# A change to a kernel

A Trainium2 kernel in raw Bass. Each change is traced through the code before it is run; then its result is given, and at the end why.

## The inputs

From the reference program:

~~~python
D_MODEL = 1024
BATCH = 1
SEQ = 256
DEPTH = 2
DEC_BATCH = 8
DEC_SEQ = 4
PAST_LEN = 2048
PAGE_SIZE = 128
MIX_WIDTH = D_MODEL
CONV_WIDTH = MIX_WIDTH // 2
CONV_K = 3
DN_HEADS = 4
DN_HEAD_DIM = (MIX_WIDTH - CONV_WIDTH) // DN_HEADS
DN_WIDTH = DN_HEADS * DN_HEAD_DIM
DN_CONV_K = 4
DN_CHUNK = 64
D_FF = 2816
N_EXPERTS = 8
TOP_K = 2
D_EXPERT = D_FF // 2
N_DENSE = (DEPTH + 1) // 2
N_MOE = DEPTH // 2
DEEPNORM_ALPHA = (2.0 * DEPTH) ** 0.25
DEEPNORM_BETA = (8.0 * DEPTH) ** -0.25
LN_EPS = 1e-5
RMS_EPS = 1e-6
OFF_CB = 0
OFF_CC = OFF_CB + CONV_WIDTH
OFF_CH = OFF_CC + CONV_WIDTH
OFF_QKV = OFF_CH + CONV_WIDTH
OFF_Z = OFF_QKV + 3 * DN_WIDTH
OFF_BETA = OFF_Z + DN_WIDTH
OFF_A = OFF_BETA + DN_HEADS
P_TOTAL = OFF_A + DN_HEADS
kernel_name = 'hymba_conv_gdn_deepnorm_adaln_step'
F32 = jnp.float32
_drawn_inputs = setup_inputs
def setup_inputs(seed: int = 0) -> dict:
    key = jax.random.key(seed)
    ks = jax.random.split(key, 32)
    nrm = jax.random.normal
    d = D_MODEL
    dt = jnp.exp(jax.random.uniform(ks[10], (DEPTH, DN_HEADS), F32, np.log(1e-3), np.log(1e-1)))
    return {
        'x_prompt': nrm(ks[0], (BATCH, SEQ, d), F32),
        'x_sample': nrm(ks[1], (DEC_BATCH, DEC_SEQ, d), F32),
        'state_conv': nrm(ks[2], (DEPTH, DEC_BATCH, CONV_K - 1, CONV_WIDTH), F32),
        'state_dn_conv': nrm(ks[3], (DEPTH, DEC_BATCH, DN_CONV_K - 1, 3 * DN_WIDTH), F32),
        'state_dn': 0.1 * nrm(ks[4], (DEPTH, DEC_BATCH, DN_HEADS, DN_HEAD_DIM, DN_HEAD_DIM), F32),
        'c_prompt': nrm(ks[5], (BATCH, d), F32),
        'c_sample': nrm(ks[6], (DEC_BATCH, d), F32),
        'w_in': nrm(ks[7], (DEPTH, d, P_TOTAL), F32) * d ** -0.5,
        'conv_w': nrm(ks[8], (DEPTH, CONV_K, CONV_WIDTH), F32) * CONV_K ** -0.5,
        'dn_conv_w': nrm(ks[9], (DEPTH, DN_CONV_K, 3 * DN_WIDTH), F32) * DN_CONV_K ** -0.5,
        'a_log': jnp.log(jax.random.uniform(ks[11], (DEPTH, DN_HEADS), F32, 1.0, 16.0)),
        'dt_bias': dt + jnp.log(-jnp.expm1(-dt)),
        'dn_norm_w': 1.0 + 0.02 * nrm(ks[12], (DEPTH, DN_HEAD_DIM), F32),
        'w_out': nrm(ks[13], (DEPTH, MIX_WIDTH, d), F32) * MIX_WIDTH ** -0.5 * DEEPNORM_BETA,
        'w_ada': nrm(ks[14], (DEPTH, d, 6 * d), F32) * d ** -0.5 * 0.2,
        'b_ada': 0.02 * nrm(ks[15], (DEPTH, 6 * d), F32),
        'ln_g': 1.0 + 0.02 * nrm(ks[16], (DEPTH, 2, d), F32),
        'ln_b': 0.02 * nrm(ks[17], (DEPTH, 2, d), F32),
        'w_ff_gate': nrm(ks[18], (N_DENSE, d, D_FF), F32) * d ** -0.5,
        'w_ff_up': nrm(ks[19], (N_DENSE, d, D_FF), F32) * d ** -0.5,
        'w_ff_down': nrm(ks[20], (N_DENSE, D_FF, d), F32) * D_FF ** -0.5 * DEEPNORM_BETA,
        'w_router': nrm(ks[21], (N_MOE, d, N_EXPERTS), F32) * d ** -0.5,
        'b_router': 0.01 * nrm(ks[22], (N_MOE, N_EXPERTS), F32),
        'w_exp_gate': nrm(ks[23], (N_MOE, N_EXPERTS, d, D_EXPERT), F32) * d ** -0.5,
        'w_exp_up': nrm(ks[24], (N_MOE, N_EXPERTS, d, D_EXPERT), F32) * d ** -0.5,
        'w_exp_down': nrm(ks[25], (N_MOE, N_EXPERTS, D_EXPERT, d), F32) * D_EXPERT ** -0.5 * DEEPNORM_BETA,
    }
def setup_inputs(seed=0):
    import zlib
    import numpy as np
    out = dict(_drawn_inputs(seed))
    spreads = {}
    factors = {'dn_norm_w': 7.359, 'b_router': 4.078}
    for name, (base, spread) in spreads.items():
        noise = np.random.default_rng([zlib.crc32(name.encode()), seed]).standard_normal(out[name].shape)
        drawn = base * np.exp(spread * noise) if base else spread * noise
        out[name] = jnp.asarray(drawn.astype(out[name].dtype))
    for name, factor in factors.items():
        out[name] = (out[name] * factor).astype(out[name].dtype)
    return out
~~~

## The kernel

This version passes the check below. Parts that the changes do not touch are left out, as marked.

~~~python
from contextlib import ExitStack
import concourse.bass as bass
from concourse import mybir
F32 = mybir.dt.float32
F32R = mybir.dt.float32r
ALU = mybir.AluOpType
ACT = mybir.ActivationFunctionType
AX_X = mybir.AxisListType.X
P = 128
D = 1024
KT = D // P
NP_ = 256
# ... lines 13 to 15 left out
N = NP_ + NS
DEPTH = 2
# ... lines 18 to 29 left out
NE = 8
DX = FF // 2
XT = DX // P
# ... lines 33 to 42 left out
W_IN = [('k', 8), ('k', 9), ('q', 6), ('q', 7), ('v', 10), ('v', 11),
# ... lines 44 to 49 left out
UNIT = 32
MOVING = 2 * N // UNIT - 1
NSLOT = (NE + MOVING) * UNIT
TT = 96
NTT = N // TT
SETS = 7
PER = P // UNIT
# ... lines 57 to 65 left out
ACT_COPIES = list(range(1, 14, 2))
POOL_COPIES = [8, 14]
DVE_COPIES = [j for j in range(MOVING) if j not in ACT_COPIES + POOL_COPIES]
def width(s):
    return WIDTH[XS[s][1]] if XS[s][0] != 'down' else 512
def set_of(j):
    return NE // PER + j // PER
def order(s):
    return [0, 1, 6, 2, 3, 4, 5] if s == NX - 1 else list(range(SETS))
def set_done(s, t):
    return SETS * s + order(s).index(t) + 1
# ... lines 77 to 83 stand in the diff
for _x in range(6):
    AT7[DOWN0 + 3 + _x // 3, 2 * (_x % 3)] = ('rest', _x % 3, _x // 3)
for _h in range(2):
    for _x in range(2):
        AT7[(DOWN0 + 5, DOWN1 + 6)[_h], 2 * _x] = ('gate', _h, _x)
for _c in range(3):
    AT7[DOWN1 + 2 + _c, 0] = ('out', _c)
IN7 = [('iota',)] + [AT7[_at] for _at in sorted(AT7)]
UG_CUT = (0, NSLOT // 2, NSLOT)
NUG = 2 * KT
ROWS = [min(P, N - c * P) for c in range(3)]
# ... lines 95 to 341 left out
        elif s[0] in ('pt', 'wo') and s[3] == 0:
# ... lines 343 to 417 left out
def rep(ap, at, n):
    a = ap.unsqueeze(at)
    shape = list(a.shape)
    shape[at] = n
    return a.broadcast_to(shape)
def program(nc, ins, outs, steps=None):
    steps = STEPS if steps is None else steps
    with ExitStack() as ctx:
# ... lines 426 to 428 left out
        def S(name):
            if name not in sems:
                sems[name] = ctx.enter_context(nc.semaphore(name))
            return sems[name]
        bank = [ctx.enter_context(nc.psum_tensor(f"bank{i}", [P, 512], F32)) for i in range(8)]
        full = [S(f"bank_full{i}") for i in range(8)]
        read = [S(f"bank_read{i}") for i in range(8)]
# ... lines 436 to 450 left out
        ident = sb("ident", [P, P])
        ones = sb("ones", [P, P])
        tri = sb("tri", [P, P])
# ... lines 454 to 476 left out
        base = nc.sbuf_base
        base = (base + 63) // 64 * 64
# ... lines 479 to 547 left out
        X = nc.alloc_sbuf_tensor_at("X", [P, NU, P], F32, offset=hi_at)
# ... lines 549 to 578 left out
        def at_m(name, off, shape, dt=F32):
            n = 1
            for x in shape[1:]:
                n *= x
            assert mask_at + 4 * (off + n) <= limit, (name, mask_at + 4 * (off + n) - limit)
            return nc.alloc_sbuf_tensor_at(name, shape, dt, offset=mask_at + 4 * off)
# ... lines 585 to 590 left out
        SGX = nc.alloc_sbuf_tensor_at("SGX", [P, SETS - 1, 512], F32, offset=uh_at)
        SGU = nc.alloc_sbuf_tensor_at("SGU", [P, P], F32, offset=uh_at + 4 * (SETS - 1) * 512)
        ZO = nc.alloc_sbuf_tensor_at("ZO", [P, 3, D], F32, offset=uh_at)
# ... lines 594 to 602 stand in the diff
        YL = at_m("YL", o + SETS * 512, [P, SETS, 512], F32R); o += 2 * SETS * 512
# ... lines 604 to 610 stand in the diff
        GSL = at_m("GSL", o, [P, SETS]); o += 8
# ... lines 612 to 617 stand in the diff
        PR = at_m("PR", o, [TT, NTT, NE]); o += NTT * NE
        EQ = at_m("EQ", o, [TT, NTT, NE]); o += NTT * NE
        SELP = at_m("SELP", o, [TT, 2 * NTT + 1, NE]); o += (2 * NTT + 1) * NE
# ... lines 621 to 626 left out
        G12 = at_m("G12", o, [TT, 2 * NTT]); o += 8
# ... lines 628 to 632 left out
        ENDS = at_m("ENDS", o, [TT, NE]); o += NE
        SHIFT = at_m("SHIFT", o, [TT, NE]); o += NE
        FIRST = at_m("FIRST", o, [TT, NE]); o += NE
# ... lines 636 to 641 stand in the diff
        def weights(s, j):
            if j < NE:
                return XW[:, s % RING, j, 0:width(s)]
# ... lines 645 to 660 left out
        def _(sp):
# ... lines 662 to 674 left out
            def step(s, i, base):
# ... lines 676 to 678 left out
                if k == 'start':
                    for c in range(3):
                        rows = min(P, N - c * P)
                        src = ins['x_prompt'][0, c * P:(c + 1) * P, :] if c < 2 else \
                            ins['x_sample'].rearrange("s t d -> (s t) d")
                        sp.dma_start(XIN[0:rows, c, :], src).then_inc(S("x_loaded"), 16)
# ... lines 685 to 750 left out
                elif k == 'moe':
                    w_of = {'gate': ins['w_exp_gate'], 'up': ins['w_exp_up'], 'down': ins['w_exp_down']}
                    for s_, (kind, c, k_) in enumerate(XS):
                        for half in range(2):
# ... lines 755 to 758 left out
                            else:
                                sp.wait_ge(S("x_set"), SETS * (s_ - RING) + 1 + half)
                                sp.wait_ge(S("act_copied"), len(ACT_COPIES) * (s_ - RING + 1))
                                sp.wait_ge(S("dve_copied"), len(DVE_COPIES) * (s_ - RING + 1))
# ... lines 763 to 766 left out
                        if s_ == RING:
                            sp.dma_start(GLB[:, 0, :], ins['ln_g'][l, 1:2, :].broadcast_to([P, D])).then_inc(S("p_loaded"), 16)
                            sp.dma_start(GLB[:, 1, :], ins['ln_b'][l, 1:2, :].broadcast_to([P, D])).then_inc(S("p_loaded"), 16)
            walk(step)
        @block.gpsimd
        def _(pool):
            count = [0]
            def then(ins_):
                count[0] += 1
                ins_.then_inc(S("pool_step"), 1)
                pool.wait_ge(S("pool_step"), count[0])
# ... lines 778 to 841 left out
            pool.wait_ge(S("o_squared"), DEPTH)
            pool.memset(WR[:, :, :], 0.0).then_inc(S("router_cleared"), 1)
            pool.wait_ge(S("units_known"), 1)
            unit = {j: pool.value_load(XID[0:1, j:j + 1], min_val=0, max_val=NE - 1) for j in POOL_COPIES}
            pool.wait_ge(S("nst_stored"), 64 * DEPTH)
            for s_ in range(NX):
                for j in POOL_COPIES:
# ... lines 849 to 852 left out
                    pool.tensor_copy(weights(s_, NE + j).unsqueeze(1),
                                     XW[:, s_ % RING, bass.ds(unit[j], 1), 0:width(s_)]).then_inc(S("pool_copied"), 1)
        @block.tensor
        def _(pe):
# ... lines 857 to 882 left out
            def spin(b, c, n):
                for _ in range(n):
                    pe.matmul(bank[b][:, c:c + P], ones[:, :], ident[:, :], start=True, stop=True)
# ... lines 886 to 916 left out
            def step(s, i, base):
# ... lines 918 to 920 left out
                if k == 'start':
                    pe.wait_ge(S("ident_made"), 1)
                    pe.wait_ge(S("x_loaded"), 48)
                    for d in range(KT):
                        for c in range(3):
                            rows = min(P, N - c * P)
# ... lines 927 to 929 left out
                elif k == 'params':
# ... lines 931 to 936 left out
                    pe.matmul(bank[1][:, 0:16], ones[0:1, :], ROW[0:1, :], start=True, stop=True).then_inc(full[1], 1)
# ... lines 938 to 1022 left out
                elif k == 'wo':
# ... lines 1024 to 1031 left out
                    elif t == 0:
                        wh = hi[half_of(x)][:, :].rearrange("p (k n) -> p k n", k=KT)
                        wl = lo[half_of(x)][:, :].rearrange("p (k n) -> p k n", k=KT)
                        for ds in [W_LOW[0:6]] + [(d,) for d in W_LOW[6:]]:
                            for y in range(2):
                                if y == 1 and ds[0] == W_LOW[0]:
                                    fill(base, 1)
                                for d in ds:
                                    if y == 0:
                                        pe.wait_ge(S("w_split"), KT * l + W_LOW.index(d) + 1)
# ... lines 1042 to 1059 left out
                elif k == 'gc':
# ... lines 1061 to 1067 left out
                    for b, u0, n_ in ((3, 0, 4), (6, 4, 4), (7, 8, 1)):
                        fill(base, b)
                        pe.matmul(bank[b][:, 0:n_ * P], ones[:, :], GU[:, u0:u0 + n_, :], start=True, stop=True).then_inc(full[b], 1)
# ... lines 1071 to 1208 left out
                elif k == 'c2':
# ... lines 1210 to 1222 left out
                    pe.matmul(bank[3][:, 0:P], WQ[:, 1, :], ident[:, :], start=False, stop=True).then_inc(full[3], 1)
# ... lines 1224 to 1314 left out
                elif k == 'moe':
                    fill(base, 7)
                    pe.matmul(bank[7][0:TT, P:2 * P], ones[:, 0:TT], tri[:, :], start=True, stop=True).then_inc(full[7], 1)
# ... lines 1318 to 1351 left out
                    pe.wait_ge(S("router_dve"), ROUTER_DVE.index("sel_made") + 1)
# ... lines 1353 to 1361 left out
                    turn_u(3)
                    for v in range(NUG):
                        d, c0, c1 = v % KT, UG_CUT[v // KT], UG_CUT[v // KT + 1]
# ... lines 1365 to 1371 stand in the diff
                            pe.wait_ge(S("onehot_made"), 2)
                        if 3 <= v < 6:
                            pe.wait_ge(S("uth_made"), 6 if v > 3 else 4)
# ... lines 1375 to 1384 left out
                    def set_waits(s_, t):
# ... lines 1386 to 1388 left out
                        else:
                            pe.wait_ge(S("act_copied"), copied(ACT_COPIES, s_, t))
                            pe.wait_ge(S("dve_copied"), copied(DVE_COPIES, s_, t))
# ... lines 1392 to 1405 left out
                    def unit_set(s_, t):
# ... lines 1407 to 1409 left out
                        for q in range(PER if t < SETS - 1 else width(s_) // P):
                            if t < SETS - 1:
                                u = PER * t + q
                                to, w_ = bank[t][UNIT * q:UNIT * q + UNIT, 0:width(s_)], weights(s_, u)
                            else:
                                u = PER * t
                                to, w_ = bank[t][UNIT * q:UNIT * q + UNIT, 0:P], weights(s_, u)[:, q * P:q * P + P]
# ... lines 1417 to 1440 stand in the diff
                        n_f = WIDTH[c] // P
                        if t == SETS - 1:
                            n_ = UNIT * n_f
                            return pe.transpose(bank[7][:, 0:n_], SGU[0:n_, :], ident[0:n_, 0:n_])
                        for f in range(n_f):
                            mm = pe.transpose(bank[7][:, f * P:f * P + P], SGX[:, t, f * P:f * P + P], ident[:, :])
# ... lines 1447 to 1451 left out
                    def gate_rows(h, x):
                        for j in range(4):
                            g_ = mod[:, l, 5 * KT + 4 * h + j, :]
# ... lines 1455 to 1466 left out
                    for s_ in range(NX):
                        for t in order(s_):
                            unit_set(s_, t)
# ... lines 1470 to 1479 stand in the diff
                                    mm = turn_x(*of)
                                elif what == 'gate':
                                    mm = gate_rows(*of)
                                else:
                                    mm = out(*of)
                                mm.then_inc(full[7], 1)
                    pe.wait_ge(read[7], base[7] + len(IN7))
# ... lines 1487 to 1494 left out
        def _(act):
# ... lines 1496 to 1523 left out
            def step(s, i, base):
# ... lines 1525 to 1527 left out
                if k == 'start':
                    act.wait_ge(S("c_loaded"), 32)
                    act.activation(CSI[:, :], CIN[:, :], ACT.Silu).then_inc(S("c_silu"), 1)
                    for d in range(1, KT, 2):
                        got(base, d)
                        act.copy(xT[:, d, :], bank[d][:, 0:N]).then_inc(read[d], 1)
# ... lines 1534 to 1537 left out
                elif k == 'ada':
                    if ada_ends(l, s[2]):
# ... lines 1540 to 1542 left out
                        act.copy(adas[:, :], bank[4][:, :]).then_inc(read[4], 1)
                elif k == 'nu':
# ... lines 1545 to 1547 left out
                    if which == 2:
                        act.wait_ge(full[7], base[7] + 1)
                        act.copy(IOTA[:, 0:P], bank[7][0:TT, P:2 * P]).then_inc(read[7], 1)
# ... lines 1551 to 1576 left out
                elif k == 'ba':
                    got(base, 7)
                    act.copy(pb[:, 0:N - NS], bank[7][:, 0:NP_])
                    act.copy(pb[:, NP_:NP_ + P].rearrange("p (h t) -> p h t", h=H), rep(bank[7][:, NP_:N], 1, H)).then_inc(read[7], 1)
# ... lines 1581 to 1626 left out
                elif k == 'pt':
                    t = s[3]
                    b = t
                    if k == 'pt':
                        what, blk_ = W_IN[s[2]]
# ... lines 1632 to 1644 left out
                        elif what == 'c':
                            got(base, b)
                            act.wait_ge(read[t], base[t])
                            act.copy(CTM[:, t, :], bank[b][:, 0:N]).then_inc(read[b], 1)
# ... lines 1649 to 1682 left out
                elif k == 'st_out':
                    q = s[2]
                    got(base, 5)
                    act.copy(NST2[:, :] if q == 2 else NST[:, q * 512:q * 512 + 512], bank[5][0:27, :]).then_inc(read[5], 1)
# ... lines 1687 to 1704 left out
                elif k == 'mt':
                    for q, b in enumerate((2, 3, 6)):
# ... lines 1707 to 1709 left out
                        act.copy(MT[:, us, :], bank[b][:, 0:w_]).then_inc(read[b], 1)
                elif k == 'wt':
# ... lines 1712 to 1715 left out
                    act.copy(WM[:, :, :, 0:NT], bank[3][:, 0:P].rearrange("p (h q t) -> p h q t", h=H, q=NSEQ)).then_inc(read[3], 1)
                elif k == 'c0':
                    got(base, 7)
                    act.copy(OT[:, :, 0:P], bank[7][:, :].rearrange("p (h t) -> p h t", h=H)).then_inc(read[7], 1)
                elif k == 'c2':
                    got(base, 7)
                    act.copy(OT[:, :, P:NP_], bank[7][:, :].rearrange("p (h t) -> p h t", h=H)).then_inc(read[7], 1)
# ... lines 1723 to 1733 left out
                elif k == 'cs_out':
                    got(base, 6)
                    act.copy(NSC[:, :], bank[6][0:18, :]).then_inc(read[6], 1)
# ... lines 1737 to 1793 left out
                elif k == 'moe':
                    act.wait_ge(S("router_pe"), ROUTER_PE.index("logits_made") + 1)
                    act.copy(pb[:, 0:N], bank[6][:, 0:N]).then_inc(S("logits_copied"), 1)
                    def ut_hi(x):
                        act.wait_ge(S("ut_full"), x + 1)
                        v = slice(x // NTT * 512, x // NTT * 512 + 512)
                        act.copy(UTH[:, x % NTT, v], bank[x][0:TT, :]).then_inc(S("uth_made"), 1)
                    for x in range(3):
                        ut_hi(x)
                    act.wait_ge(S("router_dve"), ROUTER_DVE.index("logits_shifted") + 1)
# ... lines 1804 to 1808 left out
                    act.wait_ge(S("nst_stored"), 64 * DEPTH)
                    unit = {}
                    def copy(s_, j):
                        act.copy(weights(s_, NE + j).unsqueeze(1),
                                 XW[:, s_ % RING, bass.ds(unit[j], 1), 0:width(s_)]).then_inc(S("act_copied"), 1)
                    for v in range(0, NUG, 2):
# ... lines 1815 to 1828 stand in the diff
                        kind, c, k_ = XS[s_]
                        w_ = width(s_)
                        for t in order(s_):
                            if k_ == LASTK[kind] and kind == 'gate':
                                act.wait_ge(S("x_set"), set_done(s_, t))
                                dst, src = (SGX[:, t, 0:w_], bank[t][:, 0:w_]) if t < SETS - 1 else \
                                    (SGU[0:w_ // PER, :], bank[t][0:w_ // PER, 0:P])
                                act.activation(dst, src, ACT.Silu).then_inc(S("gate_read"), 1)
# ... lines 1837 to 1842 stand in the diff
                                    act.activation(YH[:, t, :], ZT[:, :], ACT.Copy).then_inc(S("yh_made"), 1)
                            js = [j for j in ACT_COPIES if set_of(j) == t]
                            if js and s_ + 1 < NX:
# ... lines 1846 to 1848 left out
                                for j in js:
                                    copy(s_ + 1, j)
                            if (s_, t) not in AT7:
                                continue
# ... lines 1853 to 1859 stand in the diff
                                n_f = WIDTH[x] // P
                                n_ = P if y < SETS - 1 else UNIT
                                act.copy(HX[:, 4 * x:4 * x + n_f, y * P:y * P + n_],
                                         bank[7][:, 0:n_f * n_].rearrange("p (f w) -> p f w", f=n_f)).then_inc(read[7], 1)
                                act.wait_ge(read[7], base[7] + IN7.index(AT7[s_, t]) + 1)
                                act.nop().then_inc(S("h_turned"), 1)
                            elif what == 'rest':
                                read7(AT7[s_, t])
                                x, h = of
                                act.copy(ZO[0:ROWS[x], x, 512 * h:512 * h + 512], bank[7][0:ROWS[x], :]).then_inc(read[7], 1)
                            elif what == 'gate':
                                read7(AT7[s_, t])
                                n_ = (P, NS)[of[1]]
                                act.copy(GT[0:n_, of[1], :], bank[7][0:n_, :]).then_inc(read[7], 1)
                    exps()
                    for c in range(3):
# ... lines 1876 to 1878 left out
                        act.wait_ge(S("ln_rstd"), 2 * DEPTH - 1 + 2 * c + 1)
# ... lines 1880 to 1888 left out
        def _(dve):
            count = [0]
            count_u = [0]
            def then(ins_):
                count[0] += 1
                ins_.then_inc(S("dve_step"), 1)
                dve.wait_ge(S("dve_step"), count[0])
# ... lines 1896 to 1908 left out
            def centre(q):
                v = xT[:, 2 * q:2 * q + 2, :]
                dve.tensor_tensor(v, v, rep(LNM[:, :], 1, 2), ALU.subtract).then_inc(S("norm_dve"), 1)
            def make_u(U, fac, add, q, wide=True):
# ... lines 1913 to 1915 left out
                dve.tensor_tensor(v, xs, rep(fac[:, d, 1:], 3, NT), ALU.mult).then_inc(S("u_scaled"), 1)
# ... lines 1917 to 1921 left out
                dve.tensor_tensor(v, v, rep(add[:, d, 1:], 3, NT), ALU.add).then_inc(S("u_made"), 1)
# ... lines 1923 to 1933 left out
            def u_low(l, q):
                dve.wait_ge(S("uh_made"), QTR * l + q + 1)
                v = slice(2 * q, 2 * q + 2)
                dve.tensor_tensor(UL[:, v, :], U32[:, v, :], UH[:, v, :].bitcast(F32), ALU.subtract).then_inc(S("u_split"), 1)
            def w_low(l, d, x):
                dve.wait_ge(S("w_hi"), KT * l + W_HI.index(d) + 1)
                dve.tensor_tensor(WIL[:, d, :], x, WIH[:, d, :].bitcast(F32), ALU.subtract).then_inc(S("w_split"), 1)
            def low(n, m, r, b):
# ... lines 1942 to 1944 left out
                dve.tensor_tensor(lo[s_][:, 0:cols], raw[:, (n + b) % RAW, 0:cols],
                                  hi[s_][:, 0:cols].bitcast(F32), ALU.subtract).then_inc(S("lo_made"), 1)
# ... lines 1947 to 1951 left out
            def step(s, i, base):
# ... lines 1953 to 2026 left out
                elif k in ('pt', 'wo'):
# ... lines 2028 to 2045 left out
                    else:
                        what, blk_ = W_IN[s[2]]
# ... lines 2048 to 2151 left out
                elif k == 'ul':
                    dve.wait_ge(S("u_hi_made"), 2 * l + 2)
                    dve.wait_ge(full[1], TILE_FULL[l, 6, 1])
                    for h in range(2):
                        dve.tensor_tensor(UL[:, 4 * h:4 * h + 4, :], UM[:, 4 * h:4 * h + 4, :], UH2[h][:, :, :].bitcast(F32),
                                          ALU.subtract).then_inc(S("u_low_made"), 1)
                elif k == 'ts':
# ... lines 2159 to 2162 left out
                    dve.tensor_tensor(part(lo_x[slot][:, :]), part(raw[:, slot, :]), home[HOMES[j]][:, :, :].bitcast(F32),
                                      ALU.subtract).then_inc(S("tile_split"), 1)
# ... lines 2165 to 2194 left out
                elif k == 'tm':
# ... lines 2196 to 2199 left out
                    dve.tensor_tensor(TTm[:, :, :], rep(ident[:, :], 1, NU), TTm[:, :, :], ALU.subtract).then_inc(S("t_made"), 1)
# ... lines 2201 to 2204 left out
                elif k == 'Y' and s[3] == 'C':
                    got(base, 5)
                    dve.tensor_tensor(TTm[:, DEC, :], TTm[:, DEC, :], bank[5][:, 0:P], ALU.subtract).then_inc(read[5], 1)
                    dve.wait_ge(read[5], base[5] + 1)
                elif k == 'X' and s[2] < 32:
                    for b, v in diagonal(s[3]):
                        got(base, b)
                        dve.tensor_tensor(X[v, 0:DEC, v], bank[b][v, 0:32 * DEC].rearrange("p (u t) -> p u t", u=DEC),
                                          rep(lev[s[2]][v, v], 1, DEC), ALU.mult).then_inc(read[b], 1)
                    for b, _ in diagonal(s[3]):
                        dve.wait_ge(read[b], base[b] + 1)
                elif k == 'Y' and s[2] < 32:
                    for b, v in diagonal(s[3]):
                        got(base, b)
                        both = Tboth[v, :, 0:DEC, v]
                        dve.tensor_tensor(both, both, bank[b][v, :].rearrange("p (x u t) -> p x u t", x=2, u=DEC),
                                          ALU.subtract).then_inc(read[b], 1)
# ... lines 2222 to 2235 left out
                elif k == 'Y':
                    b, bt, us = GRP[s[3]]
                    n_ = len(us)
                    if s[2] >= 32:
                        for to, up, down in corners(s[2]):
# ... lines 2241 to 2247 left out
                            dve.tensor_tensor(v, v, src(up), ALU.subtract).then_inc(read[b], 1)
# ... lines 2249 to 2261 left out
                elif k == 'c1':
# ... lines 2263 to 2266 left out
                    dve.tensor_tensor(V[:, DEC, :], bank[3][:, 0:P], WQ[:, 0, :], ALU.subtract).then_inc(read[3], 1)
# ... lines 2268 to 2307 left out
                elif k == 'lnm':
                    which = 2 * l + s[2]
                    o_ = which * KT
                    g_, b_ = pT[:, 1, o_:o_ + KT], pT[:, 1, 32 + o_:32 + o_ + KT]
# ... lines 2312 to 2322 left out
                    dve.tensor_scalar(LNM[:, :], bank[6][:, 0:N], 1.0 / D, None, ALU.mult).then_inc(S("norm_dve"), 1)
# ... lines 2324 to 2329 left out
                    dve.scalar_tensor_tensor(LNR[:, :], bank[7][:, 0:N], 1.0 / D, MSQ[:, :], ALU.mult,
                                             ALU.subtract).then_inc(S("norm_dve"), 1)
# ... lines 2332 to 2334 left out
                elif k == 'nu':
                    which = 2 * l + s[2]
                    s2 = (which + 1) % 2
                    dve.wait_ge(S("norm_dve"), norm_count(NORM_DVE, which, "centre2"))
# ... lines 2339 to 2347 stand in the diff
                    U_ = UM if s2 == 0 else U32
                    def make(q):
                        dve.wait_ge(S("norm_dve"), norm_count(NORM_DVE, which, f"scale{q}"))
# ... lines 2351 to 2370 left out
                elif k == 'ffn':
                    dve.wait_ge(S("sd_stored"), 16)
                    dve.wait_ge(S("sp_stored"), 16)
                    def finish(r, c):
# ... lines 2375 to 2387 left out
                        dve.tensor_tensor(HL[:, bass.ds(j * 2, 2), :], HF[:, :, :], HH[:, bass.ds(j * 2, 2), :].bitcast(F32),
                                          ALU.subtract).then_inc(S("h_split"), 1)
# ... lines 2390 to 2419 left out
                elif k == 'moe':
# ... lines 2421 to 2430 left out
                    dve.wait_ge(S("router_pe"), ROUTER_PE.index("logits_turned") + 1)
# ... lines 2432 to 2440 left out
                    dve.tensor_tensor(PR[:, :, :], lg, rep(top, 2, NE), ALU.subtract).then_inc(S("router_dve"), 1)
# ... lines 2442 to 2445 left out
                    dve.nop().then_inc(S("router_dve"), 1)
                    def ut_lo(x):
                        dve.wait_ge(S("uth_made"), x + 1)
# ... lines 2449 to 2454 stand in the diff
                    place = bank[6][0:TT, 4 * NE:7 * NE].rearrange("p (c j) -> p c j", c=NTT)
                    then(dve.tensor_tensor(TMP8[:, :, :], rep(bank[6][0:TT, 7 * NE:8 * NE], 2, NE),
                                           rep(IOTA[:, UNIT - 1:NE * UNIT:UNIT], 1, NE), ALU.is_gt))
                    then(dve.tensor_reduce(UNITS[:, :], TMP8[:, :, :], AX_X, ALU.add))
                    then(dve.tensor_tensor(TMP8[:, :, :], rep(UNITS[:, :], 1, NE), BEFORE[:, :, :], ALU.mult))
# ... lines 2460 to 2468 left out
                    def onehot(v):
# ... lines 2470 to 2475 left out
                        op.then_inc(S("onehot_made"), 1)
                    onehot(slice(UG_CUT[0], UG_CUT[1]))
                    ut_lo(1)
                    ut_lo(2)
                    ut_lo(3)
                    ut_lo(4)
# ... lines 2482 to 2487 stand in the diff
                    then(dve.tensor_reduce(XIDF[:, :], TMPX[:, :, :], AX_X, ALU.add))
                    dve.tensor_scalar(XID[:, :], XIDF[:, :], NE - 1.0, None, ALU.min).then_inc(S("units_known"), 1)
                    def gates():
                        dve.wait_ge(S("router_exp"), 1)
                        then(dve.tensor_tensor(PR[:, :, :], PR[:, :, :], SEL[:, :, :], ALU.mult))
                        then(dve.tensor_reduce(top, PR[:, :, :], AX_X, ALU.add))
                        then(dve.reciprocal(top, top))
                        then(dve.tensor_tensor(PR[:, :, :], PR[:, :, :], rep(top, 2, NE), ALU.mult))
# ... lines 2496 to 2507 stand in the diff
                    dve.wait_ge(S("nst_stored"), 64 * DEPTH)
                    x_loaded(dve, 0, 0)
                    x_loaded(dve, 0, 1)
                    for v in range(1, NUG, 2):
# ... lines 2512 to 2521 stand in the diff
                        r_ = ROWS[c]
                        dve.tensor_tensor(ZT[0:r_, :], bank[b][0:r_, :], GT[0:r_, c // 2, :], ALU.mult).then_inc(signal, 1)
                        dve.wait_ge(signal, n_)
                        then(dve.tensor_tensor(ZO[0:r_, c, v], ZT[0:r_, :], ZO[0:r_, c, v], ALU.add))
                        return dve.bn_stats(BS[0:r_, c, h, :], ZO[0:r_, c, v])
                    for s_ in range(NX):
                        kind, c, k_ = XS[s_]
                        w_ = width(s_)
                        for t in order(s_):
# ... lines 2531 to 2536 left out
                            elif k_ == LASTK[kind] and kind == 'down':
                                if t < SETS - 1:
                                    dve.wait_ge(S("yh_made"), SETS * c + order(s_).index(t) + 1)
                                    dve.scalar_tensor_tensor(YL[:, t, :], bank[t][:, :], GSL[:, t:t + 1], YH[:, t, :].bitcast(F32),
                                                             ALU.mult, ALU.subtract).then_inc(S("yl_made"), 1)
                                else:
# ... lines 2543 to 2546 left out
                                    dve.wait_ge(S("yh_made"), SETS * c + order(s_).index(t) + 1)
                                    dve.tensor_tensor(YL[:, t, :], ZT[:, :], YH[:, t, :].bitcast(F32),
                                                      ALU.subtract).then_inc(S("yl_made"), 1)
                            js = [j for j in DVE_COPIES if set_of(j) == t]
                            if js and s_ + 1 < NX:
# ... lines 2552 to 2554 left out
                                for j in js:
                                    copy(s_ + 1, j)
# ... lines 2557 to 2570 stand in the diff
                    def centred(c):
                        rows = ROWS[c]
                        dve.wait_ge(S("y_made"), c + 1)
                        then(dve.scalar_tensor_tensor(ZO[0:rows, c, :], ZO[0:rows, c, :], MV[0:rows, c, 0:1],
                                                      GLB[0:rows, 0, :], ALU.subtract, ALU.mult))
                    def closed(c):
                        rows = ROWS[c]
                        dve.wait_ge(S("ln_rstd"), 2 * DEPTH - 1 + 2 * c + 2)
# ... lines 2579 to 2611 left out
~~~

## The check

Each version is built for the chip and then run in the instruction-level simulator with its race detector on. The run must end, and the outputs must be finite and agree with the reference within bounds. A version can fail by a data race, a semaphore race, a deadlock, NaN or inf, wrong values, a read of memory that it has not written, or a refusal by the build. The simulator fills memory that was never written with NaN and refuses most reads of bytes that still belong to an earlier tile. The race detector takes semaphore waits and drains, with what follows from them, as order. Queue order serves between TensorE's matmuls and transposes, except in the row-tile case below; on another engine it does not order a compute instruction's write after an earlier compute instruction's read, whatever the distance. It also counts as data races, when nothing orders them, two engines on one PSUM bank and 32-partition quadrant, reads included; two matmuls from different row tiles of one tiling mode into one bank and quadrant; and two Pool instructions in which different Q7 cores both read or both write the same 16 partitions, the cores being counted from each operand's start partition. A wait on an engine's compute instruction covers its earlier compute instructions. Most reads of SBUF or PSUM bytes last written under another tensor's name are refused, padding included.

## Change 1, to the kernel above

~~~diff
--- before.py
+++ after.py
@@ -77,7 +77,6 @@
 def copied(js, s, t):
     return len(js) * s + sum(set_of(j) <= t for j in js)
 AT7 = {(2, t): ('mask', t) for t in range(SETS)}
-AT7[3, 0] = ('share',)
 for _c in range(len(WIDTH)):
     for _t, _at in enumerate(((1, 0), (1, 2), (1, 4), (1, 6), (2, 1), (2, 3), (2, 5))):
         AT7[2 * KT * (_c + 1) + _at[0], _at[1]] = ('turn', _c, _t)
@@ -594,9 +593,9 @@
         GT = nc.alloc_sbuf_tensor_at("GT", [P, 2, 512], F32, offset=uh_at + 4 * 3 * D)
         UTH = at_m("UTH", 0, [TT, NTT, D], F32R)
         UTL = at_m("UTL", NTT * D, [TT, NTT, D], F32R)
-        OH = at_m("OH", 2 * NTT * D, [TT, NTT, NSLOT], F32R)
+        OH = at_m("OH", 2 * NTT * D, [TT, NTT, NSLOT + P - UNIT], F32R)
         HX = at_m("HX", 0, [P, XT, NSLOT])
-        o = XT * NSLOT
+        o = max(XT * NSLOT, 2 * NTT * D + NTT * (NSLOT + P - UNIT))
         CPU = at_m("CPU", o, [P, 512]); o += 512
         UG = at_m("UG", o, [P, KT, NSLOT])
         YH = at_m("YH", o, [P, SETS, 512], F32R)
@@ -604,7 +603,7 @@
         assert KT * NSLOT <= 2 * SETS * 512
         ST = at_m("ST", o, [P, SETS, N], F32R); o += SETS * N
         GLB = at_m("GLB", o, [P, 2, D]); o += 2 * D
-        ZT = at_m("ZT", o, [P, 512]); o += 512 + 256
+        ZT = at_m("ZT", o, [P, 512]); o += 512 + 224
         BS = at_m("BS", o, [P, 3, 2, 6]); o += 40
         MV = at_m("MV", o, [P, 3, 2]); o += 8
         RS = at_m("RS", o, [P, 3]); o += 8
@@ -612,6 +611,8 @@
         OWN = at_m("OWN", o, [P, SETS]); o += 8
         MASK4 = at_m("MASK4", o, [P, PER]); o += 8
         M2 = at_m("M2", o, [TT, NTT, 3]); o += 16
+        G3 = at_m("G3", o, [P, SETS, 3]); o += 24
+        GQ = at_m("GQ", o, [P, SETS, 6 * NTT]); o += 6 * NTT * SETS + 2
         o = max(o, (221280 - mask_at) // 4)
         IOTA = at_m("IOTA", o, [TT, NSLOT]); o += NSLOT
         IDX = at_m("IDX", o, [P, NE]); o += NE
@@ -636,6 +637,7 @@
         BEYOND = at_m("BEYOND", o, [TT, NE]); o += NE
         TMPX = at_m("TMPX", o, [TT, MOVING, NE]); o += MOVING * NE
         XIDF = at_m("XIDF", o, [TT, MOVING]); o += MOVING + 7
+        IDM = at_m("IDM", o, [TT, NTT, TT + 6], F32R); o += NTT * (TT + 6) + 6
         GSEQ = at_m("GSEQ", o, [P, KT, NS]); o += KT * NS
         XID = at_m("XID", o, [TT, MOVING], mybir.dt.int32); o += MOVING + 7
         block = ctx.enter_context(nc.Block())
@@ -1365,7 +1367,7 @@
                         if v == 0:
                             pe.wait_ge(S("uth_made"), 1)
                             pe.wait_ge(S("utl_made"), 1)
-                            spin(0, 0, 4)
+                            spin(0, 0, 30)
                             pe.wait_ge(S("uth_made"), 3)
                             pe.wait_ge(S("onehot_made"), 1)
                         elif v == KT:
@@ -1417,24 +1419,13 @@
                             mm = pe.matmul(to, x_[:, k_, UNIT * u:UNIT * u + UNIT], w_, start=(k_ == 0), stop=(k_ == LASTK[kind]))
                         mm.then_inc(S("x_set"), 1)
                     def mask(t):
+                        if t == 0:
+                            pe.wait_ge(S("share_made"), 1)
+                        else:
+                            pe.wait_ge(S("share_read"), t)
                         for c in range(NTT):
-                            if t < SETS - 1:
-                                mm = pe.transpose(bank[7][:, c * TT:c * TT + TT], OH[:, c, t * P:t * P + P].bitcast(F32), ident[0:TT, 0:TT])
-                                continue
-                            for q in range(PER):
-                                mm = pe.matmul(bank[7][UNIT * q:UNIT * q + UNIT, c * TT:c * TT + TT],
-                                               OH[:, c, t * P:t * P + UNIT].bitcast(F32), ident[0:TT, 0:TT], start=True, stop=True)
-                        return mm
-                    def share():
-                        pe.wait_ge(S("share_made"), 1)
-                        for t in range(SETS):
-                            for q in range(1 if t < SETS - 1 else PER):
-                                rows, at_ = (slice(0, P), slice(t * P, t * P + P)) if t < SETS - 1 else \
-                                    (slice(UNIT * q, UNIT * q + UNIT), slice(t * P, t * P + UNIT))
-                                for c in range(NTT):
-                                    pe.matmul(bank[7][rows, 4 * t:4 * t + 3], OH[:, c, at_].bitcast(F32), M2[:, c, :],
-                                              start=(c == 0), stop=(c == NTT - 1))
-                                mm = pe.matmul(bank[7][rows, 4 * t + 3:4 * t + 4], IOTA[0:1, at_], ones[0:1, 0:1], start=True, stop=True)
+                            mm = pe.matmul(bank[7][:, c * (TT + 6):c * (TT + 6) + TT + 6], OH[:, c, t * P:t * P + P], IDM[:, c, :],
+                                           start=True, stop=True)
                         return mm
                     def turn_h(c, t):
                         pe.wait_ge(S("up_read"), SETS * c + t + 1)
@@ -1470,10 +1461,10 @@
                             if (s_, t) in AT7:
                                 what, *of = AT7[s_, t]
                                 pe.wait_ge(read[7], base[7] + IN7.index(AT7[s_, t]))
+                                if AT7[s_, t] == ('turn', 0, 0):
+                                    pe.wait_ge(S("share_read"), SETS)
                                 if what == 'mask':
                                     mm = mask(*of)
-                                elif what == 'share':
-                                    mm = share()
                                 elif what == 'turn':
                                     mm = turn_h(*of)
                                 elif what == 'rest':
@@ -1815,14 +1806,13 @@
                         act.wait_ge(S("ug_full"), v + 1)
                         c0, c1 = UG_CUT[v // KT], UG_CUT[v // KT + 1]
                         act.copy(UG[:, v % KT, c0:c1], bank[v % 6][:, 0:c1 - c0]).then_inc(S("ug_read_act"), 1)
-                        if v == 0:
+                        if v == 2:
                             act.wait_ge(S("units_known"), 1)
-                            for j in ACT_COPIES:
-                                unit[j] = act.value_load(XID[0:1, j:j + 1], min_val=0, max_val=NE - 1)
                             x_loaded(act, 0, 0)
                             x_loaded(act, 0, 1)
-                        if v // 2 < len(ACT_COPIES):
-                            copy(0, ACT_COPIES[v // 2])
+                        for j in ACT_COPIES[v // 2 - 1:v // 2] if v else ():
+                            unit[j] = act.value_load(XID[0:1, j:j + 1], min_val=0, max_val=NE - 1)
+                            copy(0, j)
                     def read7(what):
                         act.wait_ge(full[7], base[7] + IN7.index(what) + 1)
                     for s_ in range(NX):
@@ -1837,6 +1827,7 @@
                             elif k_ == LASTK[kind] and kind == 'down':
                                 if t < SETS - 1:
                                     act.wait_ge(S("x_set"), set_done(s_, t))
+                                    act.wait_ge(S("gsl_made"), 1)
                                     act.activation(YH[:, t, :], bank[t][:, :], ACT.Copy, scale=GSL[:, t:t + 1]).then_inc(S("yh_made"), 1)
                                 else:
                                     act.wait_ge(S("spread"), c + 1)
@@ -1853,7 +1844,8 @@
                             what, *of = AT7[s_, t]
                             if what == 'mask':
                                 read7(AT7[s_, t])
-                                act.copy(ST[:, of[0], :], bank[7][:, 0:N]).then_inc(read[7], 1)
+                                act.copy(ST[:, of[0], :].rearrange("p (c w) -> p c w", c=NTT),
+                                         bank[7][:, 0:NTT * (TT + 6)].rearrange("p (c w) -> p c w", c=NTT)[:, :, 0:TT]).then_inc(read[7], 1)
                             elif what == 'turn':
                                 read7(AT7[s_, t])
                                 x, y = of
@@ -2339,9 +2331,6 @@
                     dve.wait_ge(S("ln_rstd"), which + 1)
                     if s2 == 1:
                         dve.wait_ge(S("nsc_stored"), 32 * (l + 1))
-                        if l == 1:
-                            dve.wait_ge(S("sd_stored"), 32)
-                            dve.wait_ge(S("sp_stored"), 32)
                     def scale(q):
                         v = xT[:, 2 * q:2 * q + 2, :]
                         dve.tensor_tensor(v, v, rep(LNR[:, :], 1, 2), ALU.mult).then_inc(S("norm_dve"), 1)
@@ -2449,6 +2438,8 @@
                         v = slice(x // NTT * 512, x // NTT * 512 + 512)
                         dve.tensor_tensor(UTL[:, x % NTT, v], bank[x][0:TT, :], UTH[:, x % NTT, v].bitcast(F32),
                                           ALU.subtract).then_inc(S("utl_made"), 1)
+                    dve.wait_ge(S("sd_stored"), 16 * DEPTH)
+                    dve.wait_ge(S("sp_stored"), 16 * DEPTH)
                     ut_lo(0)
                     then(dve.tensor_scalar(IOTA[:, 2 * P:4 * P], IOTA[:, 0:2 * P], float(2 * P), None, ALU.add))
                     dve.wait_ge(S("router_pe"), ROUTER_PE.index("placed") + 1)
@@ -2482,6 +2473,9 @@
                     ut_lo(5)
                     then(dve.tensor_scalar(IOTA[:, 4 * P:NSLOT], IOTA[:, 0:NSLOT - 4 * P], float(4 * P), None, ALU.add))
                     onehot(slice(UG_CUT[1], UG_CUT[2]))
+                    dve.wait_ge(S("onehot_made"), 2)
+                    dve.tensor_copy(OH[:, :, NSLOT:].rearrange("p c (q w) -> p c q w", w=UNIT),
+                                    rep(OH[:, :, NSLOT - UNIT:NSLOT].bitcast(F32), 2, PER - 1))
                     then(dve.scalar_tensor_tensor(ENDS[:, :], UNITS[:, :], float(UNIT), AHEAD[:, :], ALU.mult, ALU.add))
                     then(dve.tensor_tensor(TMPX[:, :, :], rep(ENDS[:, :], 1, MOVING),
                                            rep(IOTA[:, UNIT - 1:MOVING * UNIT:UNIT], 2, NE), ALU.is_lt))
@@ -2496,12 +2490,24 @@
                         picked(G12[:, :], PR[:, :, :])
                         dve.tensor_copy(M2[:, :, 0], S12[:, 0:NTT])
                         dve.tensor_tensor(M2[:, :, 1], G12[:, 0:NTT], G12[:, NTT:2 * NTT], ALU.subtract)
-                        dve.tensor_copy(M2[:, :, 2], G12[:, NTT:2 * NTT]).then_inc(S("share_made"), 1)
+                        then(dve.tensor_copy(M2[:, :, 2], G12[:, NTT:2 * NTT]))
+                        dve.tensor_copy(IDM[:, :, 0:TT], rep(ident[0:TT, 0:TT], 1, NTT))
+                        then(dve.tensor_copy(IDM[:, :, TT:TT + 3], M2[:, :, :]))
+                        dve.tensor_tensor(IDM[:, :, TT + 3:TT + 6], M2[:, :, :], IDM[:, :, TT:TT + 3].bitcast(F32),
+                                          ALU.subtract).then_inc(S("share_made"), 1)
                         dve.tensor_copy(GSEQ[:, :, :].rearrange("p k (s t) -> p k s t", t=NT),
                                         rep(mod[:, l, 5 * KT:6 * KT, 1:], 3, NT))
+                        then(dve.tensor_reduce(OWN[:, 0:1], tri[:, :], AX_X, ALU.add))
+                        for t in range(1, SETS - 1):
+                            dve.tensor_scalar(OWN[:, t:t + 1], OWN[:, 0:1], -1.0, t * P + P + 1.0, ALU.mult, ALU.add)
+                        for q in range(PER):
+                            op = dve.tensor_scalar(OWN[UNIT * q:UNIT * q + UNIT, SETS - 1:SETS], OWN[UNIT * q:UNIT * q + UNIT, 0:1],
+                                                   -1.0, NSLOT - UNIT + P - UNIT * q + 1.0, ALU.mult, ALU.add)
+                        then(op)
+                        dve.tensor_scalar(OWN[:, 0:1], OWN[:, 0:1], -1.0, P + 1.0, ALU.mult, ALU.add)
                         then(dve.tensor_reduce(MASK4[:, :], ident[:, :].rearrange("p (q j) -> p q j", q=PER), AX_X, ALU.add))
                     dve.wait_ge(S("units_known"), 1)
-                    unit = {j: dve.value_load(XID[0:1, j:j + 1], min_val=0, max_val=NE - 1) for j in DVE_COPIES}
+                    unit = {}
                     def copy(s_, j):
                         dve.tensor_copy(weights(s_, NE + j).unsqueeze(1),
                                         XW[:, s_ % RING, bass.ds(unit[j], 1), 0:width(s_)]).then_inc(S("dve_copied"), 1)
@@ -2512,10 +2518,10 @@
                         dve.wait_ge(S("ug_full"), v + 1)
                         c0, c1 = UG_CUT[v // KT], UG_CUT[v // KT + 1]
                         dve.tensor_copy(UG[:, v % KT, c0:c1], bank[v % 6][:, 0:c1 - c0]).then_inc(S("ug_read_dve"), 1)
-                        copy(0, DVE_COPIES[v // 2])
                         if v == 3:
                             gates()
-                    for j in DVE_COPIES[NUG // 2:]:
+                        j = DVE_COPIES[v // 2]
+                        unit[j] = dve.value_load(XID[0:1, j:j + 1], min_val=0, max_val=NE - 1)
                         copy(0, j)
                     def mixed(b, c, h, signal, n_):
                         v = slice(512 * h, 512 * h + 512)
@@ -2557,14 +2563,17 @@
                             if (s_, t) not in AT7:
                                 continue
                             what, *of = AT7[s_, t]
-                            if what == 'share':
-                                dve.wait_ge(full[7], base[7] + IN7.index(AT7[s_, t]) + 1)
-                                g_ = bank[7][:, 0:4 * SETS].rearrange("p (t x) -> p t x", x=4)
-                                dve.tensor_copy(OWN[:, :], g_[:, :, 3])
-                                then(dve.tensor_copy(GSL[:, :], g_[:, :, 2]))
-                                then(dve.tensor_tensor(OWN[:, :], OWN[:, :], g_[:, :, 0], ALU.is_equal))
-                                then(dve.tensor_tensor(OWN[:, :], OWN[:, :], g_[:, :, 1], ALU.mult))
-                                dve.tensor_tensor(GSL[:, :], GSL[:, :], OWN[:, :], ALU.add).then_inc(read[7], 1)
+                            if what == 'mask':
+                                dve.wait_ge(read[7], base[7] + IN7.index(AT7[s_, t]) + 1)
+                                dve.tensor_copy(GQ[:, t, :].rearrange("p (c x) -> p c x", c=NTT),
+                                                bank[7][:, 0:NTT * (TT + 6)].rearrange("p (c w) -> p c w", c=NTT)[:, :, TT:]).then_inc(
+                                                    S("share_read"), 1)
+                                if t == SETS - 1:
+                                    dve.wait_ge(S("share_read"), SETS)
+                                    then(dve.tensor_reduce(G3[:, :, :], GQ[:, :, :].rearrange("p t (c x) -> p t x c", x=3), AX_X, ALU.add))
+                                    then(dve.tensor_tensor(OWN[:, :], OWN[:, :], G3[:, :, 0], ALU.is_equal))
+                                    then(dve.tensor_tensor(OWN[:, :], OWN[:, :], G3[:, :, 1], ALU.mult))
+                                    dve.tensor_tensor(GSL[:, :], G3[:, :, 2], OWN[:, :], ALU.add).then_inc(S("gsl_made"), 1)
                             elif what == 'out':
                                 dve.wait_ge(full[7], base[7] + IN7.index(AT7[s_, t]) + 1)
                                 then(mixed(7, of[0], 0, read[7], base[7] + IN7.index(AT7[s_, t]) + 1))
~~~

### Trace

1. Hunks in order.
- `AT7[3, 0]` ('share') goes, so `IN7` is one shorter.
- `OH` widens to 896 columns; `o` becomes `max(8800, 8832)`; `ZT` padding goes 256 to 224; `G3`, `GQ`, `IDM` are new.
- `spin(0, 0, 30)` targets bank 0.
- PE `mask` becomes three F32R matmuls into bank 7; `share()` goes; new waits are on `share_made` and `share_read`.
- ACT loads its registers one per trip, adds a `gsl_made` wait and reads bank 7 into `ST` in strides of 102.
- DVE: the `sd_stored`/`sp_stored` waits move from 'nu' to 'moe'; it writes the `OH` tail, `IDM` and `OWN`; loads and copies are per trip; at each mask it reads bank 7 into `GQ`, then `G3` and `GSL`.

2. Constants. N=288, NTT=3, MOVING=17, NSLOT=800, SETS=7, XT=11. OH ends at 6144+3*896=8832 and CPU now starts there. Everything from CPU to ZT moves by +32 words, and the padding change restores BS. G3 needs 21 of 24 words, GQ 126 of 128, IDM 306 of 312. Does it fit? IOTA starts at the larger of `o` and the 221280 mark. `mask_at`, `limit` and several tiles are left out, so no total can be formed.

3. OH tail. The output is `[96,3,(3,32)]`, and the source `rep(...,2,3)` of columns 768:800 has the same shape with disjoint columns. DVE waits `onehot_made` 2 first, which closes the same-engine read-after-write. PE reads UG columns only below 800 meanwhile. The tail's first reader is mask(6), behind `share_made`, a later DVE increment that covers the copy.

4. IDM. M2 is finished under `then`. The ident copy is `[96,3,96]`; the hi columns 96:99 finish under `then`; the lo columns 99:102 are M2 minus the stored hi, and carry `share_made`. Both matmul operands are F32R in SBUF. Output columns are 0:102, 102:204 and 204:306, inside one 2 KiB bank. Each matmul has `start=True` on its own columns; the Trainium skill's PSUM page says `first_mm` clears bits, not data, so c=0 and c=1 results stay. Every column of the one-hot selects at most one row, so ident comes through exactly and hi plus lo restores M2.

5. Last set. mask(6) reads OH 768:896, four copies of the 32 slots. That is what the four removed quadrant matmuls gave. ST's strided read drops the six extra columns per chunk and gives 3*96=288, matching N.

6. OWN. Is it still IOTA? IOTA is the column sums of `tri` and its use at `UNIT - 1` as a count threshold fits 1-based values, so `tri[k,j]` is one for k<=j and row p sums to 128-p. For t=1: -(128-p)+257 = p+129, right. For t=5: p+641. For set 6, partition 32q+r: -(128-32q-r)+897-32q = 769+r, right for slot 768+r. Column 0 becomes p+1. The reduce is waited for, `then(op)` drains the reads of column 0 before its in-place rewrite, and MASK4's `then` covers that rewrite. Quadrant starts 0, 32, 64, 96 match between input and output.

7. Bank 7 handshake. IN7 index of mask t is 1+t. PE t=0 waits `read[7]` base+1 and `share_made`; ACT copies and increments to base+2; DVE waits base+2, reads, and gives `share_read` 1. PE t=1 waits base+2 and `share_read` 1. t=6 waits `share_read` 6 and leaves base+8. The next entry, ('turn',0,0) at (17,0), waits `share_read` 7. ACT and DVE therefore never read the bank together, and PE never overwrites an unread mask. Final `len(IN7)` counts agree.

8. Can this cycle? At (2,t) DVE performs its set-t copies for s=3, then waits for mask t. PE reaches mask t after unit_set(2,t), whose copies were made during s_=1. ACT does its copies first too. Each wait points to earlier work. The exact ring waits at 2552 to 2554 are left out, but those copies precede the mask wait.

9. GSL. `GQ` is read after DVE waits `share_read` 7. `(c x)` with x=3 gives six terms: three chunks, hi and lo. The X reduction yields exact slot and shares. Each later op is under `then`, and the last increments `gsl_made`. ACT waits for it before YH. DVE's YL reads GSL after `yh_made`, with t=0 first in every order, so t=6 is covered as well.

10. Register loads. ACT v=2..14 gives slices [0:1] to [6:7], all seven copies, after `units_known`. DVE v=1..15 gives indices 0..7, and DVE_COPIES has eight members: 0,2,4,6,10,12,15,16. The context `copy(0, j)` now sits in the v loop, once each. All units are loaded before the s_ loop uses them.

11. Spin. `uth_made` 1 and `utl_made` 1 show bank 0 was read by both engines; 30 writes there precede v=0 on the same queue, full-array tiles. No hazard.

12. Moved waits. Removed before l=1 'nu': sd and sp at 32. DVE now waits before `ut_lo(0)`, so UTL and OH stay guarded. But ACT writes UTH on `ut_full` alone, and DVE writes PR and ACT writes IOTA earlier. Do those bytes hold state staging being stored? For l=0 the same 'nu' ran with no such wait, only 'ffn' waits, so U32 and xT need none. The router tiles lie at or above the 221280 mark. UTH at mask offset 0 depends on the omitted placement; no printed line shows staging there, nor rules it out. The move adds no cycle: those stores belong to earlier steps.

13. Weighing. No certain fault appears. The riskiest new access is DVE's read of bank 7 beside ACT and PE, closed by `dve.wait_ge(read[7], ...)` and PE's `share_read` waits. The residual risks are UTH against the state stores, then the space assertion. The forecast is a pass.

Verdict before the run: it passes the check (chance of passing: 73 in 100).

### Result

The version passed the check. It also gave the right result on a Trainium2 chip.

## Why change 1 passed

A near version failed with a data race:

~~~text
PsumBankConflict: PSUM bank conflict (core 0): Activation READ(bank7) and the earlier DVE READ(bank7) both use PSUM bank 7, partitions 0-31, and nothing orders them: the earlier instruction is DVE instruction #929 and engine Activation is only synchronized with DVE instructions through #920.
Prior Instruction I-15624 : DVE TensorCopy wait:S[bank_full7]>=54 out=[dt.float32@GQ_154_set:[[126, 128], [1, 18]]] in=[dt.float32@bank7_set+96:[[512, 128], [102, 3], [1, 6]]]  update:S[share_read]++1
Current Instruction I-11992 : ACT TensorCopy wait:S[bank_full7]>=54 out=[dt.float32r@ST_143_set:[[2016, 128], [1, 288]]] in=[dt.float32@bank7_set:[[512, 128], [102, 3], [1, 96]]]  update:S[bank_read7]++1
~~~

From that version to this one:

~~~diff
--- before.py
+++ after.py
@@ -2565,5 +2565,5 @@
                             what, *of = AT7[s_, t]
                             if what == 'mask':
-                                dve.wait_ge(full[7], base[7] + IN7.index(AT7[s_, t]) + 1)
+                                dve.wait_ge(read[7], base[7] + IN7.index(AT7[s_, t]) + 1)
                                 dve.tensor_copy(GQ[:, t, :].rearrange("p (c x) -> p c x", c=NTT),
                                                 bank[7][:, 0:NTT * (TT + 6)].rearrange("p (c w) -> p c w", c=NTT)[:, :, TT:]).then_inc(
~~~

Each mask result in bank 7 now has two readers. ACT copies columns 0:96 of each 102-column chunk to `ST`, and DVE copies the last six to `GQ`. In the kernel before the change, each bank 7 entry had one reader: ACT for a mask, DVE for `share`.

The line that orders the two reads is `dve.wait_ge(read[7], base[7] + IN7.index(AT7[s_, t]) + 1)`. ACT's copy brings `read[7]` to that value. For mask 0, with index 1, DVE waits for base+2. In the other direction, PE waits `share_read` >= t before mask t, and >= 7 before `('turn', 0, 0)`. ACT therefore cannot read mask t+1 while DVE still reads mask t.

The near version waited on `full[7]`. The message shows both I-15624 (DVE) and I-11992 (ACT) with `wait:S[bank_full7]>=54`, so the same increment released both and nothing ordered them. Their columns differ (0:96 against 96:102), but the rule goes by bank and 32-partition quadrant. The message names partitions 0-31. The Trainium skill's PSUM page states the same rule and measured colliding ScalarE and VectorE reads of one bank and quadrant as an error with mostly wrong data. The near version on a chip: not run.

The trace in hindsight. The forecast was right. Step 7 decided it: it took DVE's wait at base+2 as following ACT's increment, and used `share_read` to hold PE back. The near message confirms that this wait carries the order.

Recounted against the code: 8832 words to CPU, 126 words of `GQ`, 306 of `IDM`, mask indices 1 to 7, seven ACT and eight DVE copies, `OWN` values p+129, p+641 and 769+r. 

Two doubts rested on left-out lines: the space total in step 2, and `UTH` against the state stores in step 12. The pass settles that the build accepts the space and that the checker finds no race on `UTH`.

To carry over. When a second engine is made to read a PSUM result that another engine already reads, check that its wait is on the first reader's completion rather than on the shared bank-full count, and that the next write waits for both. Disjoint columns of one bank and quadrant do not help.
